# A change to a kernel

A Trainium2 kernel in Tile. Each change is traced through the code before it is run; then its result is given, and at the end why.

## The inputs

From the reference program:

~~~python
D_MODEL = 1024
BATCH = 1
SEQ = 1024
DEPTH = 1
DEC_BATCH = 1
DEC_SEQ = 64
PAST_LEN = 256
CHUNK = 64
Q_BLOCK = 128
HEAD_DIM = 64
FOX_HEADS = 4
DIFF_HEADS = 4
DIFF_DK = 32
DIFF_DV = 64
SB_HEADS = 4
GDN_HEADS = 4
GDN_DK = 64
GDN_DV = 64
CONV_WIDTH = 4
GDN_CHUNK = CHUNK
N_BRANCH = 4
BRANCH_W = 256
D_FF = -(-(8 * D_MODEL) // (3 * 256)) * 256
EPS = 1e-6
GDN_CONV_CH = GDN_HEADS * (2 * GDN_DK + GDN_DV)
FOX_COLS = 3 * FOX_HEADS * HEAD_DIM + FOX_HEADS
DIFF_COLS = 2 * DIFF_HEADS * 2 * DIFF_DK + DIFF_HEADS * DIFF_DV
SB_COLS = 3 * SB_HEADS * HEAD_DIM
GDN_COLS = GDN_CONV_CH + 2 * GDN_HEADS + GDN_HEADS * GDN_DV
GATE_COLS = N_BRANCH * D_MODEL
N_IN = FOX_COLS + DIFF_COLS + SB_COLS + GDN_COLS + GATE_COLS
SPLITS = (FOX_COLS, FOX_COLS + DIFF_COLS, FOX_COLS + DIFF_COLS + SB_COLS, FOX_COLS + DIFF_COLS + SB_COLS + GDN_COLS)
F32 = jnp.float32
kernel_name = 'hybrid_streaming_encoder_step'
_first_inputs = setup_inputs
_narrow_inputs = setup_inputs
~~~

The reference program's inputs, by name, type and shape:

~~~text
x_prompt: float32 [1, 1024, 1024]
x_sample: float32 [1, 64, 1024]
cache_fox_k: float32 [1, 1, 256, 4, 64]
cache_fox_v: float32 [1, 1, 256, 4, 64]
cache_fox_logf: float32 [1, 1, 256, 4]
cache_diff_k: float32 [1, 1, 256, 4, 64]
cache_diff_v: float32 [1, 1, 256, 4, 64]
cache_sb_k: float32 [1, 1, 256, 4, 64]
cache_sb_v: float32 [1, 1, 256, 4, 64]
state_gdn: float32 [1, 1, 4, 64, 64]
state_gdn_conv: float32 [1, 1, 3, 768]
norm1_g: float32 [1, 1024]
w_in: float32 [1, 1024, 7436]
b_fox_f: float32 [1, 4]
diff_lq1: float32 [1, 32]
diff_lk1: float32 [1, 32]
diff_lq2: float32 [1, 32]
diff_lk2: float32 [1, 32]
diff_subln_g: float32 [1, 64]
gdn_conv_w: float32 [1, 4, 768]
gdn_a_log: float32 [1, 4]
gdn_dt_bias: float32 [1, 4]
gdn_norm_g: float32 [1, 64]
w_branch: float32 [1, 4, 256, 1024]
w_out: float32 [1, 1024, 1024]
norm2_g: float32 [1, 1024]
w_ffn_gate: float32 [1, 1024, 2816]
w_ffn_up: float32 [1, 1024, 2816]
w_ffn_down: float32 [1, 2816, 1024]
final_norm_g: float32 [1024]
~~~

## The kernel

This version passes the check below. Parts that the changes do not touch are left out, as marked.

~~~python
import math
from contextlib import ExitStack
import concourse.bass as bass
import concourse.tile as tile
from concourse import mybir
from concourse.masks import make_identity
from concourse._compat import with_exitstack
F16 = mybir.dt.float16
BF16 = mybir.dt.bfloat16
F32 = mybir.dt.float32
AF = mybir.ActivationFunctionType
ALU = mybir.AluOpType
AX = mybir.AxisListType
PSUM = bass.MemoryType.PSUM
P = 128
D = 1024
KD = D // P
SEQ, SMP, PAST = 1024, 64, 256
T = SEQ + SMP
NT = 9
NH = 4
BW = 256
# ... lines 23 to 25 left out
OFF_FOX, OFF_DIFF, OFF_SB, OFF_GDN, OFF_GATE = 0, 772, 1540, 2308, 3340
OFF_ABZ = OFF_GDN + 768
PIECES = [(0, 364), (364, 364), (728, 360)]
WS = 32.0
IWS = 1.0 / WS
PS = 1024.0
IPS = 1.0 / PS
BIG = 1e30
LAM_INIT = 0.8 - 0.6 * math.exp(0.0)
HT = T // 2
GROUPS = (2, 4, 4, 4, 4, 4)
# ... lines 37 to 43 stand in the diff
def tile_hybrid_encoder(ctx, tc, i, o):
    nc = tc.nc
    act, vec, gps, pe, sync = nc.scalar, nc.vector, nc.gpsimd, nc.tensor, nc.sync
    def acopy(out, in_, scale=1.0):
        return act.activation(out, in_, AF.Copy, scale=scale)
    def stt(out, in0, s, in1, op0, op1):
        return vec.scalar_tensor_tensor(out=out, in0=in0, scalar=s, in1=in1, op0=op0, op1=op1)
    def tt(out, in0, in1, op, eng=None):
        return (eng or vec).tensor_tensor(out=out, in0=in0, in1=in1, op=op)
# ... lines 53 to 59 left out
    gs_ = ExitStack()
    gs = gs_.enter_context(tc.tile_pool(name="gs", bufs=1, side="right"))
    up = ctx.enter_context(tc.tile_pool(name="u", bufs=1))
    wp = ctx.enter_context(tc.tile_pool(name="w", bufs=2, reuse_waits="tile"))
    pp_ = ExitStack()
    pp = pp_.enter_context(tc.tile_pool(name="ps", bufs=1, space=PSUM))
    def pd(name="pd"):
        return pp.tile([P, 512], F32, tag="d", name=name, bufs=2)
# ... lines 68 to 81 left out
    def afsel(t, cols, cm, base, op, fill):
        gps.affine_select(out=t, in_=t, compare_op=op, fill=fill, base=base, pattern=cols, channel_multiplier=cm)
# ... lines 84 to 92 left out
    def load_unit(parts, n, kk=8):
        with tc.high_priority():
            return load_unit_(parts, n, kk, wt("wh"), wt("wl"))
# ... lines 96 to 98 left out
    def wt(tag):
# ... lines 100 to 104 left out
        return pool.tile([P, 8 * BW], F16, tag=tag, name=tag, bufs=2 if pool is wp else 1)
    def load_unit_(parts, n, kk, wh, wl, w32t=None):
        wh, wl = (a.rearrange("p (k c) -> p k c", k=8) for a in (wh, wl))
        for k0 in range(0, kk, 4):
            kn = min(4, kk - k0)
            w32 = w32t() if w32t else wp.tile([P, 4, BW], F32, tag="w32", name="w32", bufs=3)
            c = 0
            for src, r0, c0, w in parts:
                with tc.issue_after(ahead[0]) if ahead else ExitStack():
# ... lines 114 to 118 left out
            acopy(wh[:, k0:k0 + kn, :n], w32[:, :kn, :n], WS)
            stt(wl[:, k0:k0 + kn, :n], w32[:, :kn, :n], WS, wh[:, k0:k0 + kn, :n], ALU.mult, ALU.subtract)
        return wh, wl
    def gemm_b(ps, n, xh, xl, tok, wu, N, ks=None):
        wh, wl = wu
        K = wh.shape[1] if ks is None else ks
# ... lines 125 to 130 left out
    def gemm_2(ps, n, xh, xl, tok, wa, wb, N):
        for k in range(KD):
            for x, q in ((xh, 0), (xh, 1), (xl, 0)):
                for h, w in enumerate((wa, wb)):
                    pe.matmul(ps[h * n:h * n + n, :N], lhsT=x[:, k, tok:tok + n], rhs=w[q][:, k, :N],
                              start=(k == 0 and x is xh and q == 0), stop=(k == KD - 1 and x is xl))
    def gemm_a(ps, wu, m0, xh, xl, off, n, K):
        wh, wl = wu
        for k in range(K):
            a = wh[:, k, m0:m0 + P]
            b = wl[:, k, m0:m0 + P]
            pe.matmul(ps[:, :n], lhsT=a, rhs=xh[:, k, off:off + n], start=(k == 0), stop=False)
            pe.matmul(ps[:, :n], lhsT=a, rhs=xl[:, k, off:off + n], start=False, stop=False)
            mm = pe.matmul(ps[:, :n], lhsT=b, rhs=xh[:, k, off:off + n], start=False, stop=(k == K - 1))
        return mm
    def rms_to(pool, xt, n, g_bc, outh, outl, tok):
        u32 = pool.tile([P, D], F32, tag="nu", name="u32", bufs=2)
# ... lines 148 to 150 left out
        ts(rs[:n], ss[:n], 1.0 / D, EPS, ALU.mult, ALU.add, eng=gps)
        tt(rs[:n], rs[:n], mh[:n], ALU.pow, eng=gps)
        stt(u32[:n], xt[:n], rs[:n], g_bc[:n], ALU.mult, ALU.mult)
        for q in range(2):
# ... lines 155 to 159 left out
            acopy(hi, pv)
            tt(lo, pv, hi, ALU.subtract)
# ... lines 162 to 165 left out
    w_in = i["w_in"][0]
    pj_ = ExitStack()
    sp_ = ExitStack()
    wa_ = ExitStack()
    sp = sp_.enter_context(tc.tile_pool(name="sp", bufs=1, side="right", reuse_waits="tile"))
    pj = pj_.enter_context(tc.tile_pool(name="pj", bufs=1, side="right", reuse_waits="tile"))
    wa = wa_.enter_context(tc.tile_pool(name="wa", bufs=1, side="right", reuse_waits="tile"))
    u1 = up.tile([P, 2, KD, T], F16, tag="u", name="u1")
    uh, ul = u1[:, 0], u1[:, 1]
    with tc.tile_pool(name="n1", bufs=1, reuse_waits="tile") as n1:
        g1 = n1.tile([P, D], F32, name="g1")
        xts = []
        with tc.high_priority():
            for t in range(NT):
                xt = n1.tile([P, D], F32, tag="xt", name="xt", bufs=6)
                early = sync.dma_start(xt[:rows(t)], xrows(t))
                xts.append(xt)
                if t == 0:
                    sync.dma_start(g1, i["norm1_g"][0].partition_broadcast(P))
                    wua = load_unit_([(w_in, 0, OFF_ABZ, 264), (w_in, 0, OFF_FOX + 768, 4)], 268, 8,
                                     *(wa.tile([P, 8 * 268], F16, name="wa" + q) for q in "hl"),
                                     lambda: wa.tile([P, 4, 268], F32, tag="wa32", name="wa32", bufs=2))
        for t in range(NT):
            rms_to(n1, xts[t], rows(t), g1, uh, ul, t * P)
    zd = tc.dram_tile([T, BW], F32, name="zd")
    ckd = tc.dram_tile([NH, SEQ + PAST + SMP], F32, name="ckd")
    qd = {b: tc.dram_tile([T, 1024], F16, name="qd_" + b) for b in ("sb", "fox", "diff")}
    KW = SEQ + PAST + SMP
    kd_ = {b: tc.dram_tile([KW, 1024 if b == "diff" else 512], F16, name="kd_" + b) for b in ("sb", "fox", "diff")}
    vd = {b: tc.dram_tile([KW, 512], F16, name="vd_" + b) for b in ("sb", "fox", "diff")}
    od = {b: tc.dram_tile([2, P, 2, T], F16, name="od_" + b) for b in ("sb", "fox")}
    gtd = {b: tc.dram_tile([D, T], F32, name="gtd_" + b) for b in ("sb", "fox", "diff", "gdn")}
    for b in ("diff", "gdn"):
        od[b] = tc.dram_tile([T, 512], F16, name="od_" + b)
# ... lines 200 to 213 left out
    wu = wua
# ... lines 215 to 254 left out
    cmp_ = cm_.enter_context(tc.tile_pool(name="cm", bufs=1, side="right", reuse_waits="tile"))
# ... lines 256 to 271 left out
    gps.dma_start(ckd, cS)
    cm_.close()
# ... lines 274 to 277 left out
    def put_k(b, src, s, n, row, r0=0):
        r = slice(r0, r0 + n)
        if b == "diff":
            ks = pj.tile([P, 8, 4, 32], F16, tag="ks", name="ks", bufs=4)
            s8 = src.rearrange("p (a e) -> p a e", e=32)
            acopy(ks[r, :, 0:2, :], bc(s8[:, :, None, :], [n, 8, 2, 32]), s)
            for q in range(2):
                stt(ks[r, :, 2 + q, :], s8, s, ks[r, :, q, :], ALU.mult, ALU.subtract)
        else:
            ks = pj.tile([P, NH, 2, 64], F16, tag="ks", name="ks", bufs=4)
            s4 = src.rearrange("p (h e) -> p h e", h=NH)
            acopy(ks[r, :, 0, :], s4, s)
            stt(ks[r, :, 1, :], s4, s, ks[r, :, 0, :], ALU.mult, ALU.subtract)
        sync.dma_start(kd_[b][row:row + n], ks[r].rearrange("p h l e -> p (h l e)"))
    def put_v(b, src, s, n, row, r0=0):
        r = slice(r0, r0 + n)
        vs = pj.tile([P, NH, 2, 64], F16, tag="vs", name="vs", bufs=4)
        s4 = src.rearrange("p (h e) -> p h e", h=NH)
        acopy(vs[r, :, 0, :], s4, s)
        stt(vs[r, :, 1, :], s4, s, vs[r, :, 0, :], ALU.mult, ALU.subtract)
        sync.dma_start(vd[b][row:row + n], vs[r].rearrange("p h l e -> p (h l e)"))
    def put_q(b, src, n, t):
        s = -IWS if b == "fox" else IWS
        if b == "diff":
            qs = pj.tile([P, 8, 2, 2, 32], F16, tag="qs", name="qs", bufs=5)
            pv = src.rearrange("p (a e) -> p a e", e=32)
            acopy(qs[:n, :, :, 0, :], bc(pv[:, :, None, :], [n, 8, 2, 32]), s)
            for q in range(2):
                stt(qs[:n, :, q, 1, :], pv, s, qs[:n, :, q, 0, :], ALU.mult, ALU.subtract)
        else:
            qs = pj.tile([P, NH, 2, 2, 64], F16, tag="qs", name="qs", bufs=5)
            pv = src.rearrange("p (a e) -> p a e", e=64)
            acopy(qs[:n, :, 0, :, :], bc(pv[:, :, None, :], [n, NH, 2, 64]), s)
            for q in range(2):
                stt(qs[:n, :, 1, q, :], pv, s, qs[:n, :, 0, q, :], ALU.mult, ALU.subtract)
# ... lines 313 to 315 left out
    def proj_bank():
        nproj[0] += 1
        if not wide[0]:
            return pd()
        return (psc if nproj[0] % 2 else pd)()
    def project(b):
        off = br_off[b]
        wq = load_unit([(w_in, 0, off, BW)], BW)
        for t in range(8):
            ps = proj_bank()
            gemm_b(ps, P, uh, ul, t * P, wq, BW)
            with tc.high_priority():
                put_q(b, ps[:, :BW], P, t)
            yield 2.6
        for which, name in zip((1, 2), br_out[b]):
            wu = load_unit([(w_in, 0, off + which * BW, BW)], BW)
            put = put_k if which == 1 else put_v
            for j in range(2):
                c32 = pj.tile([P, BW], F32, tag="ev32", name="c32", bufs=4)
                sync.dma_start(c32, i["cache_" + name][0, 0, j * P:(j + 1) * P].rearrange("p h e -> p (h e)"))
                put(b, c32, 1.0, P, SEQ + j * P)
            for t in (8, 0, 1, 2, 3, 4, 5, 6, 7):
# ... lines 338 to 340 left out
                if t == 8 and which == 1:
                    r0 = SMP
                    gemm_2(ps, n, uh, ul, t * P, wq, wu, BW)
                else:
                    gemm_b(ps, n, uh, ul, t * P, wu, BW)
                r = slice(r0, r0 + n)
                with tc.high_priority():
                    if r0:
                        put_q(b, ps[:n, :BW], n, t)
                    e32 = pj.tile([P, BW], F32, tag="ev32", name="e32", bufs=4)
                    acopy(e32[r], ps[r, :BW], IWS)
# ... lines 352 to 357 left out
                yield 2.6
# ... lines 359 to 362 left out
    def chunks(W):
        return [(c, min(512, W - c)) for c in range(0, W, 512)]
    def p_tiles(W, n):
        nb = (W + P - 1) // P
        st = at.tile([P, 2, 1024], F16, tag="st", name="st", bufs=3)
        sv = st.rearrange("p a b -> p (a b)")[:, :2 * nb * P].rearrange("p (a b) -> p a b", a=2)
        if W % P:
            vec.memset(sv[:n, :, W:], 0.0)
        pt = at.tile([P, 16, P], F16, tag="pt", name="pt", bufs=4)
        def transpose():
            sync.dma_start_transpose(out=pt[:, 0:2 * nb, 0:n], in_=sv[:n].rearrange("p a b -> p (a b)"))
            return lambda hl, j, ks: pt[:ks, hl * nb + j, 0:n]
        return sv, transpose
# ... lines 376 to 383 left out
    def pv_pair(b, pair, t, n, vt, vl, pts):
        ps = pso("pv")
        nb = len(vl)
        for j, (vi, ks) in enumerate(vl):
            for q, (vh, ph) in enumerate(((0, 0), (1, 0), (0, 1))):
# ... lines 389 to 392 left out
        acopy(os_[:, 0, :n], ps[:, :n], IPS)
        stt(os_[:, 1, :n], ps[:, :n], IPS, os_[:, 0, :n], ALU.mult, ALU.subtract)
        gps.dma_start(od[b][pair, :, :, t * P:t * P + n], os_[:, :, :n])
    def load_kv(b, pair):
# ... lines 397 to 404 left out
        cs = slice(pair * 256, (pair + 1) * 256)
# ... lines 406 to 409 left out
        qt = at.tile([P, 4, P], F16, tag="qt", name="qt", bufs=3)
        sync.dma_start_transpose(out=qt[:, :, 0:n], in_=qd[b][t * P:t * P + n, pair * 512:(pair + 1) * 512])
        return qt
    dense, side = [], []
    debt = [0.0]
    def drain(gens, last=None):
        while gens if last is None else last in gens:
            for _ in gens[0]:
                pass
            gens.pop(0)
    def fill(us):
        debt[0] += us
        debt[0] = min(debt[0], us + 4.0)
        while dense and debt[0] > 0:
            c = next(dense[0], None)
            if c is None:
                dense.pop(0)
            else:
# ... lines 428 to 434 stand in the diff
            for t in QORD:
                n, kc, W, vl = qgeom(t)
                qt = load_q("sb", pair, t, n)
                pts = []
                for hp in range(2):
                    z = at.tile([P, 1024], F32, tag="wk", name="z", bufs=6)
                    e = at.tile([P, 1024], F32, tag="wk", name="e", bufs=6)
                    cu = at.tile([P, 1024], F32, tag="wk", name="cu", bufs=6)
                    for c0, w in chunks(W):
                        ps = psc()
                        diag = W - n - c0 if c0 + w == W else None
                        scores(ps, n, w, qt[:, 2 * hp, :n], qt[:, 2 * hp + 1, :n], kT[hp], kc + c0,
                               mk_sb if diag is not None else None, diag)
                        acopy(z[:n, c0:c0 + w], ps[:n, :w], 0.125)
                    act.activation(e[:n, :W], z[:n, :W], AF.Abs)
                    act.activation(e[:n, :W], e[:n, :W], AF.Exp, scale=-1.0)
                    act.activation(e[:n, :W], e[:n, :W], AF.Ln, bias=1.0)
                    ts(cu[:n, :W], z[:n, :W], 0.0, None, ALU.max)
                    r = cu[:n, :W][:, ::-1]
                    vec.tensor_tensor_scan(out=r, data0=r, data1=e[:n, :W][:, ::-1], initial=0.0,
                                           op0=ALU.add, op1=ALU.add)
                    tt(z[:n, :W], z[:n, :W], cu[:n, :W], ALU.subtract)
# ... lines 457 to 463 stand in the diff
    def attend_fox():
        for pair in range(2):
            kT, vt = load_kv("fox", pair)
            ckb = cb.tile([P, 2, KW], F32, tag="ckb", name="ckb", bufs=1)
            for hp in range(2):
                gps.dma_start(ckb[:, hp], ckd[2 * pair + hp].partition_broadcast(P))
            for t in QORD:
                n, kc, W, vl = qgeom(t)
                qt = load_q("fox", pair, t, n)
                pts = []
                for hp in range(2):
                    s = at.tile([P, 1024], F32, tag="wk", name="s", bufs=6)
                    mn = at.tile([P, 4], F32, tag="sm", name="mn", bufs=6)
                    for c, (c0, w) in enumerate(chunks(W)):
                        ps = psc()
                        diag = W - n - c0 if c0 + w == W else None
                        scores(ps, n, w, qt[:, 2 * hp, :n], qt[:, 2 * hp + 1, :n], kT[hp], kc + c0,
                               mk_fox if diag is not None else None, diag)
                        vec.tensor_tensor_reduce(
                            out=s[:n, c0:c0 + w], in0=ps[:n, :w], in1=ckb[:n, hp, kc + c0:kc + c0 + w], scale=0.125,
                            scalar=(3e38 if c == 0 else mn[:n, c - 1:c]), op0=ALU.add, op1=ALU.min,
                            accum_out=mn[:n, c:c + 1])
                    act.activation(s[:n, :W], s[:n, :W], AF.Exp, scale=-1.0, bias=mn[:n, c:c + 1], accum_out=mn[:n, 2:3])
                    vec.reciprocal(mn[:n, 3:4], mn[:n, 2:3])
# ... lines 488 to 494 stand in the diff
    lq = gs.tile([P, 4, 32], F32, name="lq")
    for j, nme in enumerate(("diff_lq1", "diff_lq2", "diff_lk1", "diff_lk2")):
        with tc.issue_after(early.ins):
            sync.dma_start(lq[:, j], i[nme][0].partition_broadcast(P))
    tt(lq[:, 0:2], lq[:, 0:2], lq[:, 2:4], ALU.mult)
    lam = gs.tile([P, 2], F32, name="lam")
    vec.tensor_reduce(out=lam, in_=lq[:, 0:2], op=ALU.add, axis=AX.X)
    act.activation(lam, lam, AF.Exp)
    nlam = gs.tile([P, 1], F32, name="nlam")
    stt(nlam, lam[:, 1:2], -LAM_INIT, lam[:, 0:1], ALU.add, ALU.subtract)
    gsub = gs.tile([P, 64], F32, name="gsub")
    with tc.issue_after(early.ins):
# ... lines 507 to 509 left out
    def diff_out(pair, t, n, nb, vl, vt, hp, pt, o32):
        po = pso("po")
        for j, (vi, ks) in enumerate(vl):
# ... lines 513 to 516 left out
        t32 = at.tile([P, 64], F32, tag="t64", name="t32", bufs=2)
        acopy(t32[:n], po[:n, 64:P], IPS)
        stt(o32[:n, hp], po[:n, 0:64], IPS, t32[:n], ALU.mult, ALU.add)
# ... lines 520 to 524 left out
        vec.tensor_reduce(out=ss[:n, 0:2], in_=sq[:n], op=ALU.add, axis=AX.X)
        ts(ss[:n, 0:2], ss[:n, 0:2], 1.0 / 64, EPS, ALU.mult, ALU.add, eng=gps)
        tt(ss[:n, 0:2], ss[:n, 0:2], mhb[:n, 0:2], ALU.pow, eng=gps)
# ... lines 528 to 530 left out
        acopy(os_[:n, 0], o32[:n])
        tt(os_[:n, 1], o32[:n], os_[:n, 0], ALU.subtract)
        gps.dma_start(od["diff"][t * P:t * P + n].rearrange("p (l r c) -> p l r c", l=2, r=2)[:, :, pair],
                          os_[:n].rearrange("p l h e -> p l (h e)"))
    def attend_diff():
        for pair in range(2):
            kT, vt = load_kv("diff", pair)
            for t in QORD:
                n, kc, W, vl = qgeom(t)
# ... lines 540 to 542 left out
                for hp in range(2):
                    sm = at.tile([P, 16], F32, tag="sm16", name="sm16", bufs=4)
                    pr = []
                    ch = chunks(W)
                    for c in range(2):
                        p = at.tile([P, 1024], F32, tag="wk", name="p", bufs=6)
                        pss = []
                        for cc, (c0, w) in enumerate(ch):
                            ps = psc()
                            m = mk_diff if (t < 8 and c0 + w == W) else None
                            scores(ps, n, w, qt[:, 2 * hp + c, :n], None, kT[2 * hp + c], kc + c0, m, W - n - c0)
                            vec.tensor_reduce(out=sm[:n, 2 * c + cc:2 * c + cc + 1], in_=ps[:n, :w], op=ALU.max, axis=AX.X)
                            pss.append(ps)
# ... lines 556 to 561 left out
                        for cc, (c0, w) in enumerate(ch):
# ... lines 563 to 569 left out
                        pr.append((p, sm[:n, l:l + 1]))
# ... lines 571 to 573 left out
                    stt(cf, cf, l1, nlam[:n], ALU.mult, ALU.mult)
                    vec.reciprocal(r1, l1)
                    ts(r1, r1, PS, None, ALU.mult)
                    stt(p1[:n, :W], p2[:n, :W], cf, p1[:n, :W], ALU.mult, ALU.add)
                    sv, tr = p_tiles(W, n)
                    acopy(sv[:n, 0, :W], p1[:n, :W], r1)
                    stt(sv[:n, 1, :W], p1[:n, :W], r1, sv[:n, 0, :W], ALU.mult, ALU.subtract)
                    pt = tr()
                    fill(FILL_DIFF * W / 2)
                    diff_out(pair, t, n, nb, vl, vt, hp, pt, o32)
    XG = 3 + SEQ + 3 + SMP
    def gdn_project(xg):
        for u2 in range(3):
            wu = load_unit([(w_in, 0, OFF_GDN + u2 * BW, BW)], BW)
            for m in range(2):
                for off, n in PIECES:
                    ps = pd()
                    gemm_a(ps, wu, m * P, uh, ul, off, n, KD)
                    np_ = min(n, SEQ - off)
                    with tc.high_priority():
                        acopy(xg[:, 2 * u2 + m, 3 + off:3 + off + np_], ps[:, :np_], IWS)
                        if np_ < n:
                            acopy(xg[:, 2 * u2 + m, XG - SMP:], ps[:, np_:n], IWS)
# ... lines 597 to 603 stand in the diff
    last_tanh = [None]
    def gdn_pass1(g1p, xg):
        ubd = g1p.tile([P, P], F32, name="ubd")
        vec.memset(ubd, 1.0)
        afsel(ubd, [[1, P]], -1, 0, ALU.is_ge, 0.0)
        vec.memset(ubd[0:64, 64:128], 0.0)
        half = g1p.tile([P, 2, P], F32, name="half")
        vec.memset(half, 0.0)
        vec.memset(half[0:64, 0, :], 1.0)
# ... lines 613 to 624 left out
        for c in range(2):
            sl = slice(64 * c, 64 * c + 64)
            tt(ekd[sl], gc[sl, 1 + c], gc[sl, 0], ALU.subtract)
# ... lines 628 to 634 left out
        stt(fac[:, :, 4], beta, 32.0, v3(egc), ALU.mult, ALU.mult)
# ... lines 636 to 640 left out
        gcd = tc.dram_tile([36, 2, 64], F32, name="gcd")
        gps.dma_start(gcd, gcs.rearrange("p (c i) -> p c i", c=2))
# ... lines 643 to 650 left out
        for j in range(6):
            with tc.issue_after(early.ins):
                sync.dma_start(wc[:, j], i["gdn_conv_w"][0][:, j * P:(j + 1) * P].rearrange("w p -> p w"))
        ts(wc, wc, 0.5, None, ALU.mult)
        def scores_of(t, n, gt, rec2):
# ... lines 656 to 661 left out
                                  rhs=gt[:, 0:2, h, 64 * c:64 * c + 64], start=(xy == 0), stop=(xy == 1))
            pm4 = pm.rearrange("p (h v i) -> p h v i", h=NH, v=2)
            dt_t = dT[:, t * NH:(t + 1) * NH]
            a32 = g1p.tile([P, NH, 64], F32, tag="a32", name="a32", bufs=1)
            n32 = g1p.tile([P, NH, 64], F32, tag="n32", name="n32", bufs=2)
            stt(n32[:n], pm4[:n, :, 1], -(2.0 ** -10), dt_t[:n], ALU.mult, ALU.mult)
            stt(a32[:n], pm4[:n, :, 0], 2.0 ** -5, dt_t[:n], ALU.mult, ALU.mult)
            ra = rec2[:, 1024:].rearrange("p (l h e) -> p l h e", l=2, h=NH)
            acopy(ra[:n, 0], a32[:n])
# ... lines 671 to 677 stand in the diff
            width = 512 if grp == 0 else 512 + 3 + SMP
            sT = g1p.tile([P, 6, 579], F32, tag="sT", name="sT", bufs=1)
            for j in range(6):
                xT = xg[:, j, lo:]
                if grp == 1:
                    gps.dma_start(o["p_gdn_conv"][0, 0][:, j * P:(j + 1) * P].rearrange("w p -> p w"), xT[:, 512:515])
                    gps.dma_start(o["s_gdn_conv"][0, 0][:, j * P:(j + 1) * P].rearrange("w p -> p w"), xT[:, 579:582])
                y = sT[:, j, :width]
                ts(y, xT[:, 0:width], wc[:, j, 0:1], None, ALU.mult)
                for q in range(1, 4):
                    stt(y, xT[:, q:q + width], wc[:, j, q:q + 1], y, ALU.mult, ALU.add)
                th = g1p.tile([P, 579], F32, tag="th", name="th", bufs=1)
                last_tanh[0] = act.activation(th[:, :width], y, AF.Tanh)
                conv = stt(y, th[:, :width], 1.0, y, ALU.add, ALU.mult)
                yield 0.3
            if grp == 0:
                with tc.issue_after(conv.ins):
                    tt(dT, dT, bc(gc[:, 0][:, :, None], [P, 36, 64]), ALU.subtract)
                    tt(dT, dT, bc(mge[:, None, :], [P, 36, 64]), ALU.add)
                    act.activation(dT, dT, AF.Exp)
            for t in (range(0, 4) if grp == 0 else range(4, 9)):
# ... lines 699 to 705 left out
                acopy(nat[:n].rearrange("p a e -> p (a e)"), pa[:n])
# ... lines 707 to 709 left out
                vec.tensor_reduce(out=rr[:n], in_=sq[:n], op=ALU.add, axis=AX.X)
                ts(rr[:n], rr[:n], EPS, None, ALU.add, eng=gps)
                tt(rr[:n], rr[:n], mhb[:n, 0:8], ALU.pow, eng=gps)
                ff = g1p.tile([P, 6, NH], F32, tag="ff", name="ff", bufs=2)
                tt(ff[:n, 0:2], fac[:n, t, 0:2], bc(rr[:n, None, 0:4], [n, 2, NH]), ALU.mult, eng=gps)
                tt(ff[:n, 2:6], fac[:n, t, 2:6], bc(rr[:n, None, 4:8], [n, 4, NH]), ALU.mult, eng=gps)
# ... lines 716 to 722 left out
                acopy(s12[:n, 0:12, 0, :], t12[:n, 0:12])
                tt(s12[:n, 0:12, 1, :], t12[:n, 0:12], s12[:n, 0:12, 0, :], ALU.subtract)
                acopy(s12[:n, 12:16], bc(t12[:n, 12:16, None, :], [n, NH, 2, 64]))
                tt(s12[:n, 16:20], bc(t12[:n, 12:16, None, :], [n, NH, 2, 64]), s12[:n, 12:16], ALU.subtract)
# ... lines 727 to 732 left out
                for rec, v in ((rec1, 4), (rec2, 5)):
                    r4 = rec[:, 0:1024].rearrange("p (l h d e) -> p l h d e", l=2, h=NH, d=2)
                    src = bc(tv[:n, v, :, None, :], [n, NH, 2, 64])
                    acopy(r4[:n, 0], src)
                    tt(r4[:n, 1], src, r4[:n, 0], ALU.subtract)
# ... lines 738 to 740 left out
                acopy(rv[:n, 0], vb[:n])
                tt(rv[:n, 1], vb[:n], rv[:n, 0], ALU.subtract)
                gps.dma_start(r1d[t, 0:n], rec1[:n])
                yield 0.5
                if len(behind) == 2:
                    scores_of(*behind.pop(0))
                behind.append((t, n, gt, rec2))
                yield 0.5
        for b in behind:
            scores_of(*b)
            yield 0.5
    def gdn_solve():
        NP = 17 * NH
# ... lines 754 to 767 stand in the diff
                tt(X[:, :, 0:j, j + 1:32], X[:, :, 0:j, j + 1:32], tj, ALU.add)
                behind.__exit__(None, None, None)
                if j % 3 == 0:
                    yield 0.0
            for q in range(2):
                vec.memset(X[:, q].rearrange("p j i -> p (j i)")[:, 0:1024:33], 1.0)
            gps.dma_start(xd, X.rearrange("p b j i -> p (b j i)"))
            for q in range(2):
                vec.tensor_copy(tmp.rearrange("p (i j) -> p i j", j=32),
                                X[:, 0, :, 16 * q:16 * q + 16].rearrange("p j i -> p i j"))
                gps.dma_start(xtd[:, 512 * q:512 * q + 512], tmp)
    def new_state(S32, Sh, Sl):
        acopy(Sh, S32, 16.0)
        stt(Sl, S32, 16.0, Sh, ALU.mult, ALU.subtract)
    def gdn_seq(g3):
        ttbd = []
        for q in range(2):
            a = g3.tile([P, 2, NH, P], F16, name=f"ttbd{q}")
            vec.memset(a, 0.0)
            ttbd.append(a)
        t32s = []
        for q in range(2):
# ... lines 790 to 792 left out
            t32s.append(a)
        vhs = []
        for q in range(2):
            a = g3.tile([P, 2, NH, 64], F16, name=f"vh{q}")
            vec.memset(a, 0.0)
            vhs.append(a)
# ... lines 799 to 806 left out
        for t in [8] + list(range(8)):
# ... lines 808 to 810 left out
            if t in (8, 0):
                Sh, Sl = fresh_state()
                new_state(S32, Sh, Sl)
            t32 = t32s[t % 2]
            t11 = g3.tile([P, NH, 32], F32, tag="t11", name="t11", bufs=2)
            y21 = g3.tile([P, NH, 32], F32, tag="y21", name="y21", bufs=2)
            xtv = xtd.rearrange("(n h) (j i) -> n j h i", h=NH, i=32)
            xv = xd.rearrange("(n h) (b j i) -> n b j h i", h=NH, b=2, i=32)
            for c in range(nch):
# ... lines 820 to 826 stand in the diff
            for c in range(nch):
                lo_, up_ = slice(64 * c, 64 * c + 32), slice(64 * c + 32, 64 * c + 64)
                for h in range(NH):
                    pe.matmul(py[up_, 32 * h:32 * h + 32], lhsT=t32[lo_, h, 32:64], rhs=t11[lo_, h], start=True, stop=True)
                vec.tensor_copy(y21[up_], py[up_, 0:128].rearrange("p (h e) -> p h e", h=NH))
                for h in range(NH):
                    pe.matmul(px[lo_, 32 * h:32 * h + 32], lhsT=y21[up_, h], rhs=t32[up_, h, 32:64], start=True, stop=True)
                vec.tensor_copy(t32[lo_, :, 32:64], px[lo_, 0:128].rearrange("p (h e) -> p h e", h=NH))
            bd = ttbd[t % 2]
            for c in range(nch):
                sl = slice(64 * c, 64 * c + 64)
                acopy(bd[sl, 0, :, sl], t32[sl])
                tt(bd[sl, 1, :, sl], t32[sl], bd[sl, 0, :, sl], ALU.subtract)
# ... lines 840 to 853 left out
            for h in range(NH):
                for q, (a, b) in enumerate(((0, 0), (0, 1), (1, 0))):
                    pe.matmul(pu[:n, h * 64:h * 64 + 64], lhsT=bd[:n, a, h, 0:n], rhs=vb[:n, b, h], start=(q == 0), stop=(q == 2))
            for h in range(NH):
                for q, (a, b) in enumerate(((0, 0), (0, 1), (1, 0))):
                    pe.matmul(pk[:, h * P:h * P + n], lhsT=kbe[:n, a, h], rhs=bd[:n, b, h, 0:n], start=(q == 0), stop=(q == 2))
            u0 = g3.tile([P, NH, 64], F32, tag="u0", name="u0", bufs=2)
            acopy(u0[:n].rearrange("p h e -> p (h e)"), pu[:n, 0:256], 16.0)
            kc = g3.tile([P, NH, P], F16, tag="kc", name="kc", bufs=2)
            pk4 = pk.rearrange("p (h i) -> p h i", h=NH)
            acopy(kc[:, :, :n], pk4[:, :, :n])
            tt(kc[64:128, :, :n], pk4[64:128, :, :n], kc[64:128, :, :n], ALU.subtract)
            zt = g3.tile([P, BW], F32, tag="zt", name="ztg", bufs=2)
            gps.dma_start(zt[:n], zd[t * P:t * P + n])
            z4g = zt.rearrange("p (h e) -> p h e", h=NH)
            po = pgd("pog")
            for c in range(nch):
                sl = slice(64 * c, 64 * c + 64)
                e4 = eg[:, c, t * NH:(t + 1) * NH]
                pks = pgd("pks")
                for h in range(NH):
                    pe.matmul(pks[sl, h * 64:h * 64 + 64], lhsT=kc[:, h, sl], rhs=Sh[:, h], start=True, stop=False)
                    pe.matmul(pks[sl, h * 64:h * 64 + 64], lhsT=kc[:, h, sl], rhs=Sl[:, h], start=False, stop=True)
# ... lines 877 to 880 left out
                stt(vn[sl].rearrange("p h e -> p (h e)"), pks[sl, 0:256], -(2.0 ** -5),
                    u0[sl].rearrange("p h e -> p (h e)"), ALU.mult, ALU.add)
                acopy(vh[sl, 0], vn[sl])
                tt(vh[sl, 1], vn[sl], vh[sl, 0], ALU.subtract)
                pds = pgd("pds")
                for h in range(NH):
                    for q, (a, b) in enumerate(((0, 0), (0, 1), (1, 0))):
                        pe.matmul(pds[:, h * 64:h * 64 + 64], lhsT=kd[:, a, h], rhs=vh[:, b, h], start=(q == 0), stop=(q == 2))
                for h in range(NH):
                    dst = po[sl, h * 64:h * 64 + 64]
                    pe.matmul(dst, lhsT=qe[:, h, sl], rhs=Sh[:, h], start=True, stop=False)
                    pe.matmul(dst, lhsT=qe[:, h, sl], rhs=Sl[:, h], start=False, stop=False)
# ... lines 893 to 895 left out
                stt(S32.rearrange("p h e -> p (h e)"), pds[:, 0:256], 2.0 ** -9, S1.rearrange("p h e -> p (h e)"), ALU.mult, ALU.add)
# ... lines 897 to 899 left out
                yield 0.0
            if t == 8:
                gps.dma_start(o["s_gdn_state"][0, 0].rearrange("h d e -> d h e"), S32[0:64])
            if t == 7:
                gps.dma_start(o["p_gdn_state"][0, 0].rearrange("h d e -> d h e"), S32[0:64])
            sq = g3.tile([P, NH, 64], F32, tag="sqo", name="sqo", bufs=1)
            pov = po[:n, 0:256].rearrange("p (h e) -> p h e", h=NH)
            act.activation(sq[:n], pov, AF.Square)
            ss = g3.tile([P, NH], F32, tag="sso", name="sso", bufs=2)
            vec.tensor_reduce(out=ss[:n], in_=sq[:n], op=ALU.add, axis=AX.X)
            ts(ss[:n], ss[:n], 2.0 ** -18 / 64, EPS, ALU.mult, ALU.add, eng=gps)
            tt(ss[:n], ss[:n], mhb[:n, 0:NH], ALU.pow, eng=gps)
            tt(z4g[:n], z4g[:n], bc(ss[:n, :, None], [n, NH, 64]), ALU.mult)
            tt(z4g[:n], z4g[:n], pov, ALU.mult)
            os_ = g3.tile([P, 2, BW], F16, tag="osg", name="osg", bufs=2)
            acopy(os_[:n, 0], zt[:n])
# ... lines 916 to 935 stand in the diff
        with tc.issue_after(early.ins):
            for j in range(6):
                sync.dma_start(xg[:, j, 3 + SEQ:6 + SEQ], i["state_gdn_conv"][0, 0][:, j * P:(j + 1) * P].rearrange("w p -> p w"))
        ahead.append(early.ins)
# ... lines 940 to 946 stand in the diff
    ap_ = ExitStack()
    at = ap_.enter_context(tc.tile_pool(name="at", bufs=1, reuse_waits="tile"))
    with tc.issue_after(last_tanh[0].ins):
# ... lines 950 to 973 stand in the diff
    mT = up.tile([P, 2, KD, T], F16, tag="u", name="mT")
    w3p = ctx.enter_context(tc.tile_pool(name="w3", bufs=1, reuse_waits="tile"))
    w3.append(w3p)
    w_out = i["w_out"][0]
    wus = []
    def load_out(c):
        if len(wus) < 3:
            slots = [wt("wh"), wt("wl")]
        else:
            slots = [w3p.tile([P, 8 * BW], F16, name="wo" + q) for q in "hl"]
        wus.append((c, load_unit_([(w_out, 0, c * BW, BW)], BW, 8, *slots)))
    gt_pool = gp_.enter_context(tc.tile_pool(name="gates", bufs=1, reuse_waits="tile"))
# ... lines 986 to 988 left out
    mg = [(brp if d < 3 else gt_pool).tile([P, T], F32, tag=f"mg{d}", name=f"mg{d}") for d in range(KD)]
    order = ("sb", "fox", "diff", "gdn")
    for bi, b in enumerate(order):
        j = bidx[b]
        oT = brp.tile([P, 2, 2, T], F16, tag="oT", name="oT", bufs=2)
        if b in ("sb", "fox"):
            for pr in range(2):
                gps.dma_start(oT[:, :, pr], od[b][pr])
        else:
            sync.dma_start_transpose(out=oT.rearrange("p l r t -> p (l r) t"), in_=od[b])
        wbh = brp.tile([P, 2, D], F16, tag="wbh", name="wbh", bufs=2)
        wbl = brp.tile([P, 2, D], F16, tag="wbl", name="wbl", bufs=2)
        for k in range(2):
            w32 = wp.tile([P, 4, BW], F32, tag="w32", name="wb32", bufs=3)
            wv = w32.rearrange("p a b -> p (a b)")[:, :D]
            sync.dma_start(wv, wbr[j, k * P:(k + 1) * P])
            acopy(wbh[:, k], wv, WS)
            stt(wbl[:, k], wv, WS, wbh[:, k], ALU.mult, ALU.subtract)
# ... lines 1007 to 1009 left out
        for d, (off, n) in [(d, PIECES[p]) for p in (0, 2, 1) for d in range(KD)] if last else \
                [(d, p) for d in range(KD) for p in PIECES]:
            th = (brp if bi == 0 else gt_pool).tile([P, 364], F32, tag=("th0" if bi == 0 else "th"), name="thg",
                                                    bufs=(4 if bi == 0 else 12))
            sync.dma_start(th[:, :n], gtd[b][d * P:(d + 1) * P, off:off + n])
            act.activation(th[:, :n], th[:, :n], AF.Tanh)
            pt = pbk[nb_[0] % len(pbk)]("ptb")
            nb_[0] += 1
            last_ptb = gemm_a(pt, (wbh, wbl), d * P, oT[:, 0], oT[:, 1], off, n, 2)
            if bi == 0:
                stt(mg[d][:, off:off + n], th[:, :n], 1.0, pt[:, :n], ALU.add, ALU.mult)
            else:
                stt(th[:, :n], th[:, :n], 1.0, pt[:, :n], ALU.add, ALU.mult)
                tt(mg[d][:, off:off + n], mg[d][:, off:off + n], th[:, :n], ALU.add,
                   eng=vec if (d % 3 == 2 if last else off >= 728) else gps)
            if last:
                sl = slice(off, off + n)
                acopy(mT[:, 0, d, sl], mg[d][:, sl], 0.5 * IWS)
                stt(mT[:, 1, d, sl], mg[d][:, sl], 0.5 * IWS, mT[:, 0, d, sl], ALU.mult, ALU.subtract)
    gp_.close()
    br_.close()
    sp_.close()
    gs_.close()
    xp_ = ctx.enter_context(tc.tile_pool(name="X", bufs=1, reuse_waits="tile"))
    X = xp_.tile([P, 2, 28, HT], F16, name="X")
    op_ = ExitStack()
    opool = op_.enter_context(tc.tile_pool(name="op", bufs=1, reuse_waits="tile"))
    x2p = ctx.enter_context(tc.tile_pool(name="x2", bufs=1, side="right", reuse_waits="tile"))
    Sp = ctx.enter_context(tc.tile_pool(name="S", bufs=1, side="right", reuse_waits="tile"))
    x2a = x2p.tile([P, NT, D], F32, name="x2a")
    x2 = [x2a[:, t] for t in range(NT)]
    g2 = opool.tile([P, D], F32, tag="g2", name="g2")
# ... lines 1042 to 1045 left out
    HK = D // 2
    def norm_into(xt, n, u32, junk):
# ... lines 1048 to 1050 left out
        ts(rs[:n], ss[:n], 1.0 / D, EPS, ALU.mult, ALU.add, eng=gps)
        tt(rs[:n], rs[:n], mh[:n], ALU.pow, eng=gps)
        stt(u32[:n], xt[:n], rs[:n], g2[:n], ALU.mult, ALU.mult)
    xlo = [None]
    def norm_pair(xa, xb, n, col, last=False):
# ... lines 1056 to 1060 left out
        if xb is None:
            sync.dma_start(ub_[:n], xa[n:2 * n])
            norm_into(ub_, n, ub_, T3_.rearrange("p a b -> p (a b)")[:, :D])
        else:
            norm_into(xb, n, ub_, ub_)
        tt(T3_[:n, 0], ub[:n, 0], ua[:n, 0], ALU.subtract)
        tt(ub[:n, 0], ub[:n, 1], ub[:n, 0], ALU.subtract)
        tt(T3_[:n, 1], ub[:n, 1], T3_[:n, 0], ALU.subtract)
        tt(T3_[:n, 2], ua[:n, 1], T3_[:n, 1], ALU.subtract)
        for src, b0, nb in ((ua, 0, 2), (ub, 2, 2), (T3_, 4, 3)):
            if last and b0 == 2:
                yield
            sh = opool.tile([P, 3, HK], F16, tag="nst", name="nsh", bufs=4)
            sl = opool.tile([P, 3, HK], F16, tag="nst", name="nsl", bufs=4)
            acopy(sh[:n, :nb], src[:n])
            xlo[0] = tt(sl[:n, :nb], src[:n], sh[:n, :nb], ALU.subtract)
            for hl, st in ((0, sh), (1, sl)):
                sync.dma_start_transpose(out=X[:, hl, 4 * b0:4 * (b0 + nb), col:col + n],
                                         in_=st[:n, :nb].rearrange("p a b -> p (a b)"))
    pob = (pd, pgd, pd, pgd)
    def out_tile(t, c, wu):
# ... lines 1082 to 1084 left out
        with tc.issue_after(last_ptb.ins):
            gemm_b(ps, n, mT[:, 0], mT[:, 1], t * P, wu, BW)
        cs = slice(c * BW, (c + 1) * BW)
        stt(x2[t][:n, cs], ps[:n, :BW], IWS, x2[t][:n, cs], ALU.mult, ALU.add)
# ... lines 1089 to 1092 left out
    def out_sample():
        for (ca, wa_), (cb2, wb_) in (wus[0:2], wus[2:4]):
            ps = pob[nb_[0] % len(pob)]("pout")
            nb_[0] += 1
            with tc.issue_after(last_ptb.ins):
                gemm_2(ps, SMP, mT[:, 0], mT[:, 1], 8 * P, wa_, wb_, BW)
            for r, c in ((slice(0, SMP), ca), (slice(SMP, P), cb2)):
                cs = slice(c * BW, (c + 1) * BW)
                stt(x2[8][r, cs], ps[r, :BW], IWS, x2[8][r, cs], ALU.mult, ALU.add)
# ... lines 1102 to 1105 left out
    for t in PAIRED:
        if t == 8:
            out_sample()
        else:
            for c, wu in wus:
                out_tile(t, c, wu)
        norm_rest = out_pair(t)
        next(norm_rest, None)
    pp_.close()
# ... lines 1115 to 1117 left out
    with tc.tile_pool(name="ps2", bufs=1, space=PSUM) as pf:
        hbig = up.tile([P, HSLOT, 2, T], F16, tag="u", name="hT")
        def bank(tag):
            return pf.tile([P, 512], F32, tag=tag, name="p" + tag, bufs=2)
        def w32t(k, c):
            a = wp.tile([P, 4, BW], F32, tag="w32", name="w32f", bufs=3)
            return a.rearrange("p a b -> p (a b)")[:, :k * c].rearrange("p (k c) -> p k c", k=k)
        def ffn_weights(f):
            with tc.high_priority():
                g32 = w32t(8, P)
                u32 = w32t(8, P)
                for dst, src in ((g32, wg), (u32, wuu)):
                    (gps if f < 2 else sync).dma_start(dst, src[:, f * P:(f + 1) * P].rearrange("(k p) c -> p k c", p=P))
                if f == 1:
                    wait_x = tc.issue_after(xlo[0].ins)
# ... lines 1133 to 1155 left out
        def prod(ps, w, xb, c0, n, start, after=None):
# ... lines 1157 to 1166 left out
        def ffn_block(f, piece_major=False):
# ... lines 1168 to 1171 left out
            def tmp(tag):
                if ft is not None:
                    return ft.tile([P, 288], F32, tag=tag, name=tag, bufs=2)
                if tag == "p1":
                    t0.append(opool.tile([P, 3, 256], F32, tag="nst", name="t0", bufs=4))
                return t0[0][:, ("p1", "U2", "p5").index(tag)]
            def tmp2(tag):
                if ft is not None:
                    return ft.tile([P, 2, 288], F32, tag=tag, name=tag, bufs=2)
                if tag == "s2":
                    t0.append(opool.tile([P, 2, 2, 256], F32, tag="g2", name="t2", bufs=1))
# ... lines 1183 to 1234 left out
            if piece_major:
# ... lines 1236 to 1242 left out
                ft = ctx.enter_context(tc.tile_pool(name="ft", bufs=1, side="right", reuse_waits="tile"))
# ... lines 1244 to 1250 left out
        def down(f0, hts):
            K = len(hts)
# ... lines 1253 to 1290 left out
        for t in (8, 0, 1, 2, 3, 4, 5, 6, 7):
# ... lines 1292 to 1302 left out
            behind = tc.issue_after(acc[t + 1].ins) if t < 7 else ExitStack()
# ... lines 1304 to 1318 left out
def kernel(**inputs):
# ... lines 1320 to 1325 left out
    arrays, ins, outs = {}, {}, {}
    for name in _INS:
        a = _np.ascontiguousarray(inputs[name])
        arrays[f"in_{name}_dram"] = a
        ins[name] = nc.dram_tensor(f"in_{name}_dram", a.shape, _mybir.dt.from_np(a.dtype), kind="ExternalInput").ap()
    for name, shape in _OUTS:
        outs[name] = nc.dram_tensor(f"out_{name}_dram", shape, _mybir.dt.float32, kind="ExternalOutput").ap()
# ... lines 1333 to 1336 left out
~~~

## The check

Each version is built for the chip and then run in the instruction-level simulator with its race detector on. The run must end, and the outputs must be finite and agree with the reference within bounds. A version can fail by a data race, a semaphore race, a deadlock, NaN or inf, wrong values, a read of memory that it has not written, or a refusal by the build. The simulator fills memory that was never written with NaN and refuses most reads of bytes that still belong to an earlier tile. Tile gives a tile its slot at its first write; tiles of one tag take their slots in the order in which the code first writes them, while other ready work may be reordered; a deadlock over slots is found when the kernel is built.

## Change 1, to the kernel above

~~~diff
--- before.py
+++ after.py
@@ -37,7 +37,7 @@
 HSLOT = 6
 PAIRED = (8, 0, 4, 1, 5, 2, 6, 3, 7)
 QORD = (7, 6, 5, 4, 3, 2, 8, 1, 0)
-FILL_SB, FILL_FOX, FILL_DIFF, FILL_GDN = 0.0143, 0.006, 0.0155, 8
+FILL_SB, FILL_FOX, FILL_DIFF, FILL_GDN = 0.0143, 0.0085, 0.0155, 8
 def rows(t):
     return P if t < 8 else SMP
 @with_exitstack
@@ -428,7 +428,7 @@
                 debt[0] -= c
         if side and next(side[0], None) is None:
             side.pop(0)
-    sb_mark = [None]
+    at_mark = [None]
     def attend_sb():
         for pair in range(2):
             kT, vt = load_kv("sb", pair)
@@ -457,7 +457,7 @@
                     act.activation(z[:n, :W], z[:n, :W], AF.Exp)
                     sv, tr = p_tiles(W, n)
                     acopy(sv[:n, 0, :W], z[:n, :W], PS)
-                    sb_mark[0] = stt(sv[:n, 1, :W], z[:n, :W], PS, sv[:n, 0, :W], ALU.mult, ALU.subtract)
+                    stt(sv[:n, 1, :W], z[:n, :W], PS, sv[:n, 0, :W], ALU.mult, ALU.subtract)
                     pts.append(tr())
                 fill(FILL_SB * W)
                 pv_pair("sb", pair, t, n, vt, vl, pts)
@@ -488,7 +488,7 @@
                     ts(mn[:n, 3:4], mn[:n, 3:4], PS, None, ALU.mult)
                     sv, tr = p_tiles(W, n)
                     acopy(sv[:n, 0, :W], s[:n, :W], mn[:n, 3:4])
-                    stt(sv[:n, 1, :W], s[:n, :W], mn[:n, 3:4], sv[:n, 0, :W], ALU.mult, ALU.subtract)
+                    at_mark[0] = stt(sv[:n, 1, :W], s[:n, :W], mn[:n, 3:4], sv[:n, 0, :W], ALU.mult, ALU.subtract)
                     pts.append(tr())
                 fill(FILL_FOX * W)
                 pv_pair("fox", pair, t, n, vt, vl, pts)
@@ -597,7 +597,7 @@
     r1d = tc.dram_tile([NT, P, 1536], F16, name="r1d")
     r2d = tc.dram_tile([NT, P, 1536], F16, name="r2d")
     qed = tc.dram_tile([T, 512], F16, name="qed")
-    nd = tc.dram_tile([18, NH, 64, 64], F32, name="nd")
+    nd = tc.dram_tile([18, NH, 3, 32, 32], F32, name="nd")
     xd = tc.dram_tile([17 * NH, 2048], F32, name="xd")
     xtd = tc.dram_tile([17 * NH, 1024], F32, name="xtd")
     eg = gs.tile([P, 2, 36], F32, name="eg")
@@ -671,7 +671,9 @@
             tt(ra[:n, 1], a32[:n], ra[:n, 0], ALU.subtract)
             sync.dma_start(r2d[t, 0:n], rec2[:n])
             for c in range(1 if t == 8 else 2):
-                gps.dma_start(nd[2 * t + c].rearrange("h j i -> j h i"), n32[64 * c:64 * c + 64])
+                for b, (j0, i0) in enumerate(((0, 0), (32, 32), (0, 32))):
+                    gps.dma_start(nd[2 * t + c, :, b].rearrange("h j i -> j h i"),
+                                  n32[64 * c + j0:64 * c + j0 + 32, :, i0:i0 + 32])
         behind = []
         for grp in range(2):
             lo = 512 * grp
@@ -754,14 +756,12 @@
         with tc.tile_pool(name="gp2", bufs=1, side="right", reuse_waits="tile") as g2p:
             X = g2p.tile([NP, 2, 32, 32], F32, name="X")
             tmp = g2p.tile([NP, 512], F32, name="tmpx")
-            for q in range(2):
-                sl = slice(32 * q, 32 * q + 32)
-                gps.dma_start(X[:, q], nd[0:17, :, sl, sl].rearrange("n h j i -> (n h) j i"))
+            gps.dma_start(X.rearrange("p b j i -> p b (j i)"), nd[0:17, :, 0:2].rearrange("n h b j i -> (n h) b (j i)"))
             for _ in range(3):
                 yield 0.0
             for j in range(1, 31):
                 r = 31 - j
-                behind = tc.issue_after(sb_mark[0].ins) if j == 1 else ExitStack()
+                behind = tc.issue_after(at_mark[0].ins) if j == 1 else ExitStack()
                 behind.__enter__()
                 tj = tmp[:, :2 * j * r].rearrange("p (b c i) -> p b c i", b=2, c=j)
                 tt(tj, bc(X[:, :, 0:j, j:j + 1], [NP, 2, j, r]), bc(X[:, :, j:j + 1, j + 1:32], [NP, 2, j, r]), ALU.mult)
@@ -820,7 +820,7 @@
                 up, dn = slice(64 * c, 64 * c + 32), slice(64 * c + 32, 64 * c + 64)
                 sync.dma_start(t32[up, :, 0:32], xv[2 * t + c, 0])
                 sync.dma_start(t32[dn, :, 32:64], xv[2 * t + c, 1])
-                sync.dma_start(t32[up, :, 32:64], nd[2 * t + c, :, 0:32, 32:64].rearrange("h j i -> j h i"))
+                sync.dma_start(t32[up, :, 32:64], nd[2 * t + c, :, 2].rearrange("h j i -> j h i"))
                 sync.dma_start(t11[64 * c:64 * c + 32], xtv[2 * t + c])
             py = pgd("py")
             px = pgd("px")
@@ -916,20 +916,19 @@
             tt(os_[:n, 1], zt[:n], os_[:n, 0], ALU.subtract)
             gps.dma_start(od["gdn"][t * P:t * P + n], os_[:n].rearrange("p l c -> p (l c)"))
     bidx = {"fox": 0, "diff": 1, "sb": 2, "gdn": 3}
-    def spill_gates(b, sp):
+    def spill_gates(b, sp, d2):
         j = bidx[b]
-        for d2 in range(4):
-            wu = load_unit([(w_in, 0, OFF_GATE + j * D + d2 * BW, BW)], BW)
-            for m in range(2):
-                d = 2 * d2 + m
-                for off, n in PIECES:
-                    pg = pd("pgs")
-                    gemm_a(pg, wu, m * P, uh, ul, off, n, KD)
-                    th = sp.tile([P, 364], F32, tag="ths", name="ths", bufs=2)
-                    with tc.high_priority():
-                        acopy(th[:, :n], pg[:, :n], 0.5 * IWS)
-                    gps.dma_start(gtd[b][d * P:(d + 1) * P, off:off + n], th[:, :n])
-                    yield 3.7
+        wu = load_unit([(w_in, 0, OFF_GATE + j * D + d2 * BW, BW)], BW)
+        for m in range(2):
+            d = 2 * d2 + m
+            for off, n in PIECES:
+                pg = pd("pgs")
+                gemm_a(pg, wu, m * P, uh, ul, off, n, KD)
+                th = sp.tile([P, 364], F32, tag="ths", name="ths", bufs=2)
+                with tc.high_priority():
+                    acopy(th[:, :n], pg[:, :n], 0.5 * IWS)
+                gps.dma_start(gtd[b][d * P:(d + 1) * P, off:off + n], th[:, :n])
+                yield 3.7
     with tc.tile_pool(name="gp1", bufs=1, side="right", reuse_waits="tile") as g1p:
         xg = g1p.tile([P, 6, XG], F32, name="xg")
         vec.memset(xg[:, :, 0:3], 0.0)
@@ -940,7 +939,7 @@
         gdn_project(xg)
         ahead.clear()
         proj = [project(b) for b in ("sb", "fox", "diff")]
-        dense += proj
+        dense += proj[0:2]
         for w in gdn_pass1(g1p, xg):
             fill(w * FILL_GDN)
     drain(dense, proj[0])
@@ -950,24 +949,27 @@
         pre = act.preload_act_table_set("natural_log_exp_and_others")
     wide[0] = False
     with tc.issue_after(pre.ins):
-        side.append(gdn_solve())
+        dense += [spill_gates(b, sp, d2) for b in gtd for d2 in range(4)]
         attend_sb()
-    drain(dense)
-    drain(side)
-    pj_.close()
+    drain(dense, proj[1])
+    drain(dense, dense[0])
     cb_ = ExitStack()
     cb = cb_.enter_context(tc.tile_pool(name="cb", bufs=1, side="right", reuse_waits="tile"))
+    dense.insert(0, proj[2])
+    side.append(gdn_solve())
+    attend_fox()
+    drain(dense, proj[2])
+    drain(side)
+    cb_.close()
+    pj_.close()
     gd_ = ExitStack()
     g3 = gd_.enter_context(tc.tile_pool(name="gp3", bufs=1, side="right", reuse_waits="tile"))
-    dense += [spill_gates(b, sp) for b in gtd]
     side.append(gdn_seq(g3))
-    attend_fox()
+    attend_diff()
     drain(side)
     gd_.close()
-    cb_.close()
     br_ = ExitStack()
     brp = br_.enter_context(tc.tile_pool(name="br", bufs=1, side="right", reuse_waits="tile"))
-    attend_diff()
     drain(dense)
     ap_.close()
     gp_ = ExitStack()
~~~

### Trace

1. Hunks, in the diff's order.
 - `FILL_FOX` goes from 0.006 to 0.0085.
 - `sb_mark` becomes `at_mark`, and its assignment moves from the sb `stt` to the fox `stt`.
 - `nd` changes from `[18, NH, 64, 64]` to `[18, NH, 3, 32, 32]`. Three GpSimd DMAs per chunk write it.
 - `X` is loaded by one DMA instead of two, and `issue_after` takes `at_mark`.
 - The `t32` upper right block reads `nd[2 * t + c, :, 2]`.
 - `spill_gates` takes `d2` and handles one weight unit.
 - Only `proj[0:2]` enters `dense` at first.
 - The phases become sb with gates, fox with `proj[2]` and `gdn_solve`, then diff with `gdn_seq`. The lifetimes of `pj`, `cb`, `gp3` and `br` move accordingly.

2. Contents of `nd`. `n32` is `[P, NH, 64]`, with partition 64c+j and free dims (h, i).
 - For b=0 the source is `n32[64c:64c+32, :, 0:32]`, shape [32,4,32]. The destination `nd[2t+c, :, 0]` is [4,32,32], viewed as [32,4,32].
 - b=1 takes rows 64c+32..64c+63 and columns 32..63. b=2 takes rows 64c..64c+31 and columns 32..63.
 - At t=0 the indices are 0 and 1; at t=4 they are 8 and 9; at t=8 only c=0 runs, giving index 16 and reading partitions 0..63, which the `:n` write with n=64 fills.
 - The highest source partition is 64+32+31 = 127. The dropped block (j≥32, i<32) must have no reader. The old readers were the two diagonal blocks and `[0:32, 32:64]`, so none is lost.

3. Load of `X`. The source is [17,4,2,32,32] with n stride 4·3·1024 = 12288 and h stride 3072. Since 4·3072 = 12288, `(n h)` merges into 68 rows, equal to `NP = 17 * NH`. The block stride is 1024, and (j i) is contiguous. The destination view is [68,2,1024], whose leading dim alone steps partitions, as the Trainium skill's SBUF page requires. Blocks 0 and 1 are what q=0 and q=1 loaded before. Index 17 is never written, since at t=8 only c=0 runs, and this load does not read it, because the slice ends at 17.

4. Read into `t32`. `nd[2t+c, :, 2]` as `j h i` is [32,4,32], equal to `t32[up, :, 32:64]`. That is the old block j 0..31, i 32..63, so the values match. `nd` is a `tc.dram_tile`, so its accesses are tracked and these DMAs are ordered by completion semaphores.

5. Is `at_mark[0]` still None when `gdn_solve` uses it? The generator is now appended just before `attend_fox`. Each `fill` advances `side` once, and it comes after both hp passes, which set `at_mark[0]`. The first three fills end at the three `yield 0.0`, and the fourth reaches j=1. The mark is then the fox `stt` of the fourth tile, already traced. The NoSync edge points backwards in code order, and the fox `stt` waits for nothing in `gdn_solve`, so no cycle forms. `behind.__exit__` comes before the next yield, so the context does not leak. Yields number 3 plus 10 (j=3,6,...,30), so the 14th fill ends it; fox gives 18.

6. Are the producers of each attention complete?
 - `drain(dense, proj[0])` precedes `attend_sb`.
 - `drain(dense, proj[1])` precedes `attend_fox`. It does nothing if `proj[1]` has already been popped, which means exhausted.
 - `drain(dense, proj[2])` precedes `attend_diff`.
 - After fox `xd` and `xtd` are complete before `gdn_seq` begins, at the latest through `drain(side)`.
 
 The yield 0.0 differs from None, so `next(side[0], None) is None` does not drop a generator early.

7. Weight slots, tags `wh`/`wl` with two buffers. `project` holds `wq` and its K unit together until t=8 of K. A half-run gate unit beside them would need a third slot, with its last reads traced after that wait. Can that occur when `proj[2]` is inserted at the front? The sb fills give about 0.0143·4928·2 ≈ 141 units of work, taking W as 1024 down to 128 plus 320. At most 67.6 goes to `proj[1]`, so gate units have started. `drain(dense, dense[0])` ends whichever one is current. Sixteen gate units of 22.2 total 355, so `dense[0]` exists. From then on generators run one at a time, and each unit's last matmul is traced before the next load. The deadlock suspicion does not survive that drain.

8. The gate units. The comprehension over `gtd` and d2 0..3 makes 16 calls; d = 2·d2+m covers 0..7 in each branch, and `PIECES` covers 0..1087. All are drained before `ap_.close()` and before `mT` takes tag "u", so `gtd` is whole when the merge reads it and `u1` is alive at each gate matmul. `ths` has two buffers, each released by its own DMA.

9. Pool nesting on the right side. During fox it is gs, sp, pj, cb, with gp2 opened inside the generator. gp2 closes when the 14th fill ends the generator; after fox `cb_.close()` and `pj_.close()` follow in stack order. gp3 opens and closes around diff, and br opens after it. `proj[2]` still finds `pj` open. `attend_diff` used no `cb` tile in the passing code, where `cb_` was closed before it.

10. Space during fox. `pj` shows ks 4·2048, vs 4·1024, qs 5·2048 and ev32 4·1024, or 26624 bytes. `ckb` is 10752, and gp2 is 8192+2048 = 10240. These make 47616. The old pairing of cb with gp3 had 10752 plus at least 19456 printed bytes, and more in the unprinted record, state and query tiles. No total can be formed since `at` and `gs` are partly left out, so a small risk remains.

11. PSUM. `gdn_seq` now runs beside diff, which holds up to two `psc` banks in `pss`; its own `po` stays live across a yield. The definitions of `psc`, `pso` and `pgd` are left out. `wide[0]` is False, so projections and gates use `pd` only. Nothing printed shows `pgd` sharing a tag with `psc`, and within one tile Tile orders same-bank accesses of two engines.

12. Names. `b`, `j0` and `i0` are local to `scores_of`, and the input dict `i` is not rebound. The label i in the rearrange strings is only text. The GpSimd queue gets three `nd` DMAs per chunk instead of one; their source `n32` rotates over two buffers, and each reuse waits for all its readers through Tile's release.

13. Weighing. No certain fault appears. The riskiest new access is the single `X` load from the repacked `nd`, closed by 4·3072 = 12288 and the matching block order. The riskiest ordering is `proj[2]` ahead of the gates, closed by `drain(dense, dense[0])`. What remains is unprinted space and PSUM tags. The forecast is a pass.

Verdict before the run: it passes the check (chance of passing: 85 in 100).

### Result

The version passed the check. It also gave the right result on a Trainium2 chip.

## Why change 1 passed

A near version deadlocked:

~~~text
DeadlockException: Deadlock detected!
Tile wh_6643 (needed by I-6647, InstActivation from kernel.py::48) is waiting for a slot of tag 'wh' (without tag= or offset=, a tile's tag is its name) of pool 'w' (bufs=2); all of that tag's slots are held by wh_6048, wh_6207.
Tile w32_7464 (needed by I-7465, InstDMACopy from kernel.py::114) is waiting for a slot of tag 'w32' (without tag= or offset=, a tile's tag is its name) of pool 'w' (bufs=3); all of that tag's slots are held by w32_6645, w32_6649, w32_7460.
[cut]
~~~

From that version to this one:

~~~diff
--- before.py
+++ after.py
@@ -917,18 +917,17 @@
             gps.dma_start(od["gdn"][t * P:t * P + n], os_[:n].rearrange("p l c -> p (l c)"))
     bidx = {"fox": 0, "diff": 1, "sb": 2, "gdn": 3}
-    def spill_gates(b, sp):
+    def spill_gates(b, sp, d2):
         j = bidx[b]
-        for d2 in range(4):
-            wu = load_unit([(w_in, 0, OFF_GATE + j * D + d2 * BW, BW)], BW)
-            for m in range(2):
-                d = 2 * d2 + m
-                for off, n in PIECES:
-                    pg = pd("pgs")
-                    gemm_a(pg, wu, m * P, uh, ul, off, n, KD)
-                    th = sp.tile([P, 364], F32, tag="ths", name="ths", bufs=2)
-                    with tc.high_priority():
-                        acopy(th[:, :n], pg[:, :n], 0.5 * IWS)
-                    gps.dma_start(gtd[b][d * P:(d + 1) * P, off:off + n], th[:, :n])
-                    yield 3.7
+        wu = load_unit([(w_in, 0, OFF_GATE + j * D + d2 * BW, BW)], BW)
+        for m in range(2):
+            d = 2 * d2 + m
+            for off, n in PIECES:
+                pg = pd("pgs")
+                gemm_a(pg, wu, m * P, uh, ul, off, n, KD)
+                th = sp.tile([P, 364], F32, tag="ths", name="ths", bufs=2)
+                with tc.high_priority():
+                    acopy(th[:, :n], pg[:, :n], 0.5 * IWS)
+                gps.dma_start(gtd[b][d * P:(d + 1) * P, off:off + n], th[:, :n])
+                yield 3.7
     with tc.tile_pool(name="gp1", bufs=1, side="right", reuse_waits="tile") as g1p:
         xg = g1p.tile([P, 6, XG], F32, name="xg")
@@ -951,7 +950,8 @@
     wide[0] = False
     with tc.issue_after(pre.ins):
-        dense += [spill_gates(b, sp) for b in gtd]
+        dense += [spill_gates(b, sp, d2) for b in gtd for d2 in range(4)]
         attend_sb()
     drain(dense, proj[1])
+    drain(dense, dense[0])
     cb_ = ExitStack()
     cb = cb_.enter_context(tc.tile_pool(name="cb", bufs=1, side="right", reuse_waits="tile"))
~~~

The easiest break is in tag `wh` of pool `w`, which has two buffers. `project` loads `wq`, then its K unit, and last reads `wq` in `gemm_2(ps, n, uh, ul, t * P, wq, wu, BW)` at t=8, after the K load. It therefore needs both slots at once. After `attend_sb` the front of `dense` can be a gate generator stopped inside a unit, whose remaining matmuls are traced only when it is resumed. `dense.insert(0, proj[2])` places the projection ahead of it. `drain(dense, dense[0])` finishes that generator first, so its slot can be released.

The near version lacks that line. Its message has `wh_6643`, written by activation I-6647, waiting while `wh_6048` and `wh_6207` hold both slots. They are likely the half-run gate unit and `wq`, with `wh_6643` the K unit. Staging tiles `w32_6645` and `w32_6649`, likely that K load's, stay held, so `w32_7464` waits as well.

Splitting `spill_gates` by `d2` limits the drain to one unit of 6 yields instead of a branch of 24; draining a whole branch generator would also clear the slot (not run). The slot rule comes from the message and the stated check. The order of slot use comes from the code.

The trace in hindsight. The forecast was right. Step 7 decided it: it found the third-slot danger and the drain that closes it. Its figures recount: 4928 columns, 140.9, 67.6, 22.2, 355.2. One sentence in it is false: "each unit's last matmul is traced before the next load". The K load is traced before the last use of `wq`; two units live at once fit two slots. Step 10's "at least 19456 printed bytes" holds as a bound, but not all of it is printed: the gp3 tiles with printed shapes sum to 17440 bytes, and the 2048 bytes of the two `t32s` tiles follow only from their uses as [P, NH, 64] in F32. Steps 10 and 11 rested on left-out pool and PSUM definitions; the pass settles that the build found space and no slot deadlock, and the chip result was right.

To carry over. When a generator is put ahead of others that share a two-slot weight tag, check whether the displaced one can be paused with its unit unread to the end, and count the units the new one holds at once.
